# A change to a kernel

A Trainium2 kernel in Tile. Each change is traced through the code before it is run; then its result is given, and at the end why.

## The inputs

From the reference program:

~~~python
D_MODEL = 1024
BATCH = 1
SEQ = 256
DEPTH = 2
CHUNK = 64
N_MIXERS = 2
N_GLA_LAYERS = (DEPTH + 1) // 2
N_LRU_LAYERS = DEPTH // 2
EPS = 1e-6
GLA_HEADS = 4
GLA_DK = D_MODEL // 2 // GLA_HEADS
GLA_DV = D_MODEL // GLA_HEADS
GLA_QK = GLA_HEADS * GLA_DK
GLA_VD = GLA_HEADS * GLA_DV
GLA_GATE_RANK = 16
GLA_GATE_TAU = 16.0
GLA_IN = 2 * GLA_QK + 2 * GLA_VD + GLA_GATE_RANK
LRU_WIDTH = D_MODEL
LRU_BLOCKS = 4
LRU_BLOCK_W = LRU_WIDTH // LRU_BLOCKS
CONV_W = 4
LRU_C = 8.0
N_EXPERTS = 16
N_GROUPS = 4
EXPERTS_PER_GROUP = N_EXPERTS // N_GROUPS
TOP_K = 2
D_EXPERT = 512
kernel_name = "hybrid_gla_rglru_grouped_moe_adaln"
_drawn_inputs = setup_inputs
def setup_inputs(seed: int = 0) -> dict:
    key = jax.random.key(seed)
    ks = iter(jax.random.split(key, 40))
    f32 = jnp.float32
    def nrm(shape, scale):
        return jax.random.normal(next(ks), shape, f32) * scale
    def gain(shape):
        return 1.0 + nrm(shape, 0.05)
    D = D_MODEL
    p = {}
    p["x"] = nrm((BATCH, SEQ, D), 1.0)
    p["c"] = nrm((BATCH, D), 1.0)
    p["gla_w_in"] = nrm((N_GLA_LAYERS, D, GLA_IN), D ** -0.5)
    p["gla_w_gate_up"] = nrm((N_GLA_LAYERS, GLA_GATE_RANK, GLA_QK), GLA_GATE_RANK ** -0.5)
    p["gla_b_gate"] = nrm((N_GLA_LAYERS, GLA_QK), 0.1)
    p["gla_norm_g"] = gain((N_GLA_LAYERS, GLA_DV))
    p["gla_w_out"] = nrm((N_GLA_LAYERS, GLA_VD, D), GLA_VD ** -0.5)
    p["lru_w_in"] = nrm((N_LRU_LAYERS, D, 2 * LRU_WIDTH), D ** -0.5)
    p["lru_conv_w"] = nrm((N_LRU_LAYERS, CONV_W, LRU_WIDTH), CONV_W ** -0.5)
    p["lru_conv_b"] = nrm((N_LRU_LAYERS, LRU_WIDTH), 0.02)
    p["lru_w_r"] = nrm((N_LRU_LAYERS, LRU_BLOCKS, LRU_BLOCK_W, LRU_BLOCK_W), LRU_BLOCK_W ** -0.5)
    p["lru_b_r"] = nrm((N_LRU_LAYERS, LRU_BLOCKS, LRU_BLOCK_W), 0.02)
    p["lru_w_i"] = nrm((N_LRU_LAYERS, LRU_BLOCKS, LRU_BLOCK_W, LRU_BLOCK_W), LRU_BLOCK_W ** -0.5)
    p["lru_b_i"] = nrm((N_LRU_LAYERS, LRU_BLOCKS, LRU_BLOCK_W), 0.02)
    u = jax.random.uniform(next(ks), (N_LRU_LAYERS, LRU_WIDTH), f32, 0.9, 0.999)
    a_base = u ** (1.0 / LRU_C)
    p["lru_lambda"] = jnp.log(a_base) - jnp.log1p(-a_base)
    p["lru_w_out"] = nrm((N_LRU_LAYERS, LRU_WIDTH, D), LRU_WIDTH ** -0.5)
    p["router_w"] = nrm((D, N_EXPERTS), D ** -0.5)
    p["router_bias"] = nrm((N_EXPERTS,), 0.01)
    p["moe_w_gate"] = nrm((DEPTH, N_EXPERTS, D, D_EXPERT), D ** -0.5)
    p["moe_w_up"] = nrm((DEPTH, N_EXPERTS, D, D_EXPERT), D ** -0.5)
    p["moe_w_down"] = nrm((DEPTH, N_EXPERTS, D_EXPERT, D), D_EXPERT ** -0.5)
    p["norm_mix_g"] = gain((DEPTH, D))
    p["norm_ffn_g"] = gain((DEPTH, D))
    p["ada_w"] = nrm((DEPTH, D, 6 * D), 0.5 * D ** -0.5)
    p["ada_b"] = nrm((DEPTH, 6 * D), 0.02)
    p["final_norm_g"] = gain((D,))
    return p
def setup_inputs(seed=0):
    import zlib
    import numpy as np
    out = dict(_drawn_inputs(seed))
    spreads = {}
    factors = {'lru_conv_b': 2.69, 'lru_b_r': 64.0, 'lru_b_i': 8.0}
    for name, (base, spread) in spreads.items():
        noise = np.random.default_rng([zlib.crc32(name.encode()), seed]).standard_normal(out[name].shape)
        drawn = base * np.exp(spread * noise) if base else spread * noise
        out[name] = __import__('jax').numpy.asarray(drawn.astype(out[name].dtype))
    for name, factor in factors.items():
        out[name] = (out[name] * factor).astype(out[name].dtype)
    return out
~~~

## The kernel

This version passes the check below. Parts that the changes do not touch are left out, as marked.

~~~python
from contextlib import ExitStack
import concourse.bass as bass
import concourse.tile as tile
from concourse import mybir
from concourse.bass import ds
F32 = mybir.dt.float32
I32 = mybir.dt.int32
AF = mybir.ActivationFunctionType
OP = mybir.AluOpType
AX = mybir.AxisListType
PSUM = bass.MemoryType.PSUM
P = 128
D = 1024
S = 256
NM = S // P
DE = 512
NE = 16
NG = 4
EPS = 1e-6
BIG = 1e30
FAR = 4096.0
UNITS = [
# ... lines 23 to 25 left out
    [("r", 1, 3), ("r", 8, 1)],
    [("r", 2, 3), ("r", 9, 1)],
    [("r", 3, 2), ("r", 4, 2)],
    [("r", 5, 2), ("r", 6, 2)],
    [("r", 7, 2), ("r", 10, 1), ("r", 11, 1)],
# ... lines 31 to 47 stand in the diff
    def get(self, name):
        assert self.names[self.at] == name, (self.names[self.at], name)
        self.ahead(self.at + self.look)
        t = self.tiles[self.at]
        self.tiles[self.at] = None
        self.at += 1
        return t
def trunk(ctx, tc, I, out):
# ... lines 56 to 79 stand in the diff
    after = cst.tile([P, P], F32, name="after")
    strict = cst.tile([P, P], F32, name="strict")
    chunk = cst.tile([P, 2], F32, name="chunk")
    iot = cst.tile([P, P], F32, name="iot")
    pid = cst.tile([P, 1], F32, name="pid")
    G.iota(iot, pattern=[[1, P]], base=0, channel_multiplier=0, allow_small_or_imprecise_dtypes=True)
    G.iota(pid, pattern=[[0, 1]], base=0, channel_multiplier=1, allow_small_or_imprecise_dtypes=True)
    V.memset(ones, 1.0)
    V.tensor_scalar(ident, iot, pid, None, op0=OP.is_equal)
    V.tensor_scalar(strict, iot, pid, None, op0=OP.is_gt)
# ... lines 90 to 92 left out
    V.tensor_scalar(after, iot, pid, None, op0=OP.is_lt)
    V.memset(after[64:128, 0:64], 0.0)
    half = cst.tile([P, 16], F32, name="half")
    V.memset(half, -0.5)
    utab = cst.tile([P, 8], F32, name="utab")
    G.iota(utab, pattern=[[P, 8]], base=0, channel_multiplier=0, allow_small_or_imprecise_dtypes=True)
    putab = cst.tile([P, 8], F32, name="putab")
    V.tensor_scalar(putab, utab, pid, None, op0=OP.add)
# ... lines 101 to 114 stand in the diff
    G.dma_start(rw.rearrange("p (h j) e -> p h (j e)", j=4), I["router_w"].rearrange("(h p j) e -> p h (j e)", p=P, j=4))
    rows = cst.tile([1, NE], F32, name="rows")
    G.dma_start(rows, I["router_bias"].rearrange("(o e) -> o e", o=1))
    cvr = cst.tile([64, P], F32, name="cvr")
    G.dma_start(cvr[0:32], I["lru_conv_w"][0].rearrange("j (c p) -> (j c) p", p=P))
    G.dma_start(cvr[32:40], I["lru_conv_b"][0].rearrange("(c p) -> c p", p=P))
    G.dma_start(cvr[40:48], I["lru_b_r"][0].rearrange("b (c p) -> (b c) p", p=P))
    G.dma_start(cvr[48:56], I["lru_b_i"][0].rearrange("b (c p) -> (b c) p", p=P))
    G.dma_start(cvr[56:64], I["lru_lambda"][0].rearrange("(c p) -> c p", p=P))
# ... lines 124 to 128 left out
    rb = cst.tile([P, NE], F32, name="rb")
    ps = bank()
# ... lines 131 to 155 left out
    def moe_piece(l, name, kind, i, s):
        src = I[name][l]
# ... lines 158 to 172 left out
    def plan(l, text):
        for n in text.split():
            if n[0] == "a":
                stream.add("a", *ada_pieces(l, int(n[1]), int(n[2])))
            elif n[0] == "A":
                stream.add("a", *ada_pieces(1, int(n[1]), int(n[2])))
            elif n[0] == "i":
                w = (gw_in, lw_in)[l]
                stream.add("i", k_piece(w, 0, int(n[1]) * 512), k_piece(w, 1, int(n[1]) * 512))
            elif n == "r":
                stream.add("r", gate_piece(I["lru_w_r"][0]), gate_piece(I["lru_w_i"][0]))
            elif n == "o":
# ... lines 185 to 205 stand in the diff
                A.copy(d, ps)
# ... lines 207 to 278 stand in the diff
            T.matmul(ps, hT[:, k, m * P:(m + 1) * P], w[k // 4][:, k % 4, :], start=k == 0, stop=k == 7)
        return ps
    def get2():
        return [stream.get("i").rearrange("p (j n) -> p j n", j=4) for _ in range(2)]
    def gla(h, hT):
        ps = bank()
        for k in range(8):
            T.matmul(ps[0:16, 0:S], wa[:, k, :], hT[:, k, :], start=k == 0, stop=k == 7)
        alr = sm.tile([17, S], F32, name="alr", bufs=1)
        V.memset(alr, 1.0)
        V.tensor_copy(alr[0:16], ps[0:16, 0:S])
        wgu = s2("wgu")[0:17]
        G.dma_start(wgu[0:16], I["gla_w_gate_up"][0])
# ... lines 292 to 298 stand in the diff
        for m in range(NM):
            A.copy(v[:, m, 0:512], tok_proj(hT, m, w))
        for m in range(NM):
            ps = bank()
            T.matmul(ps, alr[:, m * P:(m + 1) * P], wgu, start=True, stop=True)
            A.activation(ed[:, m], ps, AF.Abs)
            A.activation(ed[:, m], ed[:, m], AF.Exp, scale=-1.0)
            A.activation(ed[:, m], ed[:, m], AF.Ln, bias=1.0)
            V.scalar_tensor_tensor(la[:, m], ps, 0.0, ed[:, m], op0=OP.min, op1=OP.subtract)
# ... lines 308 to 323 left out
        for m in range(NM):
            ps = tok_proj(hT, m, w)
            for c in range(2):
                V.scalar_tensor_tensor(kd[:, 2 * m + c], ps, chunk[:, c:c + 1], ed[:, m], op0=OP.mult, op1=OP.mult)
        fill(2)
        qT = mid("qT").rearrange("p (h t) -> p h t", h=4)
        w = get2()
        for hd in range(4):
            ps = bank()
# ... lines 333 to 340 stand in the diff
                ps = bank()
                for hh in range(2):
                    hd = 2 * h2 + hh
                    T.matmul(ps[:, hh * 256:(hh + 1) * 256], kd[:, c, hd * P:(hd + 1) * P],
                             v[:, c // 2, hd * 256:(hd + 1) * 256], start=True, stop=True)
                for hh in range(2):
                    hd = 2 * h2 + hh
                    if c == 0:
                        V.tensor_copy(St[c][:, hd], ps[:, hh * 256:(hh + 1) * 256])
                    else:
                        V.scalar_tensor_tensor(St[c][:, hd], St[c - 1][:, hd], gam[:, hd * 4 + c:hd * 4 + c + 1],
                                               ps[:, hh * 256:(hh + 1) * 256], op0=OP.mult, op1=OP.add)
        ngB = sm.tile([P, 256], F32, name="ngB", bufs=1)
# ... lines 354 to 360 stand in the diff
                ps = tok_proj(hT, m, w)
                d = sg[:, m, hf * 512:(hf + 1) * 512]
                A.activation(d, ps, AF.Silu)
                d3 = d.rearrange("p (h n) -> p h n", h=2)
                V.tensor_mul(d3, d3, ngB[:, None, :].to_broadcast([P, 2, 256]))
# ... lines 366 to 372 stand in the diff
            junk = s2("tmp")
            for hd in range(4):
                o = pso[hd // 2][:, (hd % 2) * 256:(hd % 2 + 1) * 256]
                for c in range(2):
                    T.matmul(o[64 * c:64 * c + 64], qT[:, hd, m * P + 64 * c:m * P + 64 * c + 64], St[2 * m + c][:, hd],
                             start=True, stop=True)
# ... lines 379 to 390 stand in the diff
                for j in range(4):
                    k = 4 * b + j
                    T.transpose(ps[:, j * P:(j + 1) * P], sg[:, m, k * P:(k + 1) * P], ident)
                (A.copy if b == 0 else V.tensor_copy)(
                    oT[:, 4 * b:4 * b + 4, m * P:(m + 1) * P], ps.rearrange("p (j t) -> p j t", j=4))
        return oT
    def lru_consts():
        cv = cst.tile([P, 64], F32, name="cv")
        ps = bank()
# ... lines 400 to 407 left out
        A.activation(e, e, AF.Exp, scale=-1.0)
        V.tensor_scalar(s, e, 2.0, None, op0=OP.add)
# ... lines 410 to 412 left out
        V.tensor_scalar(t, q, 2.0 / 17.0, 2.0 / 15.0, op0=OP.mult, op1=OP.add)
        for n in (13, 11, 9, 7, 5, 3, 1):
            V.tensor_mul(t, t, q)
            V.tensor_scalar(t, t, 2.0 / n, None, op0=OP.add)
        V.tensor_mul(t, t, s)
        V.tensor_scalar(q, lam, -1.0, 0.0, op0=OP.mult, op1=OP.max)
        V.tensor_add(t, t, q)
        sp = cst.tile([P, 2, 8], F32, name="sp")
        V.tensor_scalar(sp[:, 0], t, -8.0, None, op0=OP.mult)
# ... lines 422 to 431 stand in the diff
                T.matmul(ps[:, 0:S], w[k // 4][:, k % 4, ct * P:(ct + 1) * P], hT[:, k, :], start=k == 0, stop=k == 7)
            return ps[:, 0:S]
        for cc in range(2):
# ... lines 435 to 452 stand in the diff
                    c = 2 * b + jt
                    ps = bank()
                    for it in range(2):
                        T.matmul(ps[:, 0:S], wg[:, 2 * b + it, jt * P:(jt + 1) * P], xc[:, 2 * b + it, :],
                                 start=it == 0, stop=it == 1)
                    A.activation(dst[:, c], ps[:, 0:S], AF.Sigmoid, bias=cv[:, off + c:off + c + 1])
# ... lines 459 to 465 left out
        fill(2)
        for c in range(8):
            A.activation(r[:, c], r[:, c], AF.Exp, scale=sp[:, 0, c:c + 1])
        for c in range(0, 8, 4):
            A.activation(th[:, c:c + 4], th[:, c:c + 4], AF.Sqrt)
        for c in range(0, 8, 4):
            q = slice(c, c + 4)
            G.tensor_tensor(ig[:, q], ig[:, q], xc[:, q], op=OP.mult)
            V.scalar_tensor_tensor(th[:, q], r[:, q], 1.0, th[:, q], op0=OP.add, op1=OP.mult)
# ... lines 475 to 590 stand in the diff
                for j in range(4):
                    for m in range(NM):
                        hv = h[:, m, :].rearrange("t (b p j) -> t b j p", b=2, j=4)
                        T.matmul(ps[:, j * P:(j + 1) * P], hv[:, b, j, :], oh[:, m], start=m == 0, stop=m == 1)
# ... lines 595 to 600 stand in the diff
            V.tensor_add(wt[:, 0], wt[:, 0], wt[:, 1])
            return wt[:, 0]
        def groups(unit):
            w = min(n for _, _, n in unit)
            w = {1: 1, 2: 2, 4: 4}[w]
            res, at = [], 0
            for i, (_, _, n) in enumerate(unit):
                for q in range(0, n, w):
                    res.append((i, (at + q) * 32, w * 32))
# ... lines 610 to 620 left out
        def down_proj(unit, aT):
            ps = [bank(), bank()]
            for s in range(2):
                w = [stream.get("u").rearrange("p (j n) -> p j n", j=2) for _ in unit]
                for j in range(2):
                    k = 2 * s + j
                    for hf in range(2):
                        for i, p0, n in groups(unit):
                            T.matmul(ps[hf][p0:p0 + n], aT[:, k, p0:p0 + n], w[i][:, j, hf * 512:(hf + 1) * 512],
                                     start=k == 0, stop=k == 3)
            return ps
        def scatter(y, wt):
            for m in range(NM):
                for hf in range(2):
                    sl = slice(hf * 512, (hf + 1) * 512)
# ... lines 636 to 646 stand in the diff
            pu = up_proj(unit, xg)
            act = s2("act")
# ... lines 649 to 655 stand in the diff
            for k in range(4):
                T.transpose(ps[:, k * P:(k + 1) * P], av[:, k // 2, k % 2, :], ident)
            aT = s2("aT").rearrange("p (k t) -> p k t", k=4)
            A.copy(aT, ps.rearrange("p (k t) -> p k t", k=4))
            py = down_proj(unit, aT)
            for hf in range(2):
                sl = slice(hf * 512, (hf + 1) * 512)
                V.tensor_mul(y[:, sl], py[hf], g2[:, sl])
            pend = (y, wt)
            y = yn
        scatter(*pend)
        flag = nc.values_load(R["flag"][0:1, 0:1], min_val=0, max_val=1)
        with tc.If(flag > 0):
# ... lines 669 to 712 stand in the diff
    h, hT = norm_mod(g, s)
# ... lines 714 to 746 stand in the diff
        "router_bias", "moe_w_gate", "moe_w_up", "moe_w_down", "norm_mix_g", "norm_ffn_g", "ada_w", "ada_b",
        "final_norm_g"]
def kernel(**inputs):
    import numpy as np
# ... lines 751 to 763 left out
~~~

## The check

Each version is built for the chip and then run in the instruction-level simulator with its race detector on. The run must end, and the outputs must be finite and agree with the reference within bounds. A version can fail by a data race, a semaphore race, a deadlock, NaN or inf, wrong values, a read of memory that it has not written, or a refusal by the build. The simulator fills memory that was never written with NaN and refuses most reads of bytes that still belong to an earlier tile. Tile gives a tile its slot at its first write; tiles of one tag take their slots in the order in which the code first writes them, while other ready work may be reordered; a deadlock over slots is found when the kernel is built. The race detector takes semaphore waits and drains, with what follows from them, as order. Queue order serves between TensorE's matmuls and transposes, except in the row-tile case below; on another engine it does not order a compute instruction's write after an earlier compute instruction's read, whatever the distance. It also counts as data races, when nothing orders them, two engines on one PSUM bank and 32-partition quadrant, reads included; two matmuls from different row tiles of one tiling mode into one bank and quadrant; and two Pool instructions in which different Q7 cores both read or both write the same 16 partitions, the cores being counted from each operand's start partition. A wait on an engine's compute instruction covers its earlier compute instructions. Most reads of SBUF or PSUM bytes last written under another tensor's name are refused, padding included.

## Change 1, to the kernel above

~~~diff
--- before.py
+++ after.py
@@ -31,17 +31,20 @@
 ]
 NS = 4
 ND = NE - NS
-RING = 12
+SLOTS = 15
 class Stream:
     def __init__(self, pool, look):
         self.pool, self.look = pool, look
         self.fns, self.names, self.tiles = [], [], []
         self.at = 0
+        self.also = {}
     def add(self, name, *fns):
         self.fns.extend(fns)
         self.names.extend([name] * len(fns))
     def ahead(self, n):
         while len(self.tiles) < min(n, len(self.fns)):
+            if len(self.tiles) in self.also:
+                self.also.pop(len(self.tiles))()
             t = self.pool.tile([P, 2048], F32, name="w")
             self.fns[len(self.tiles)](t)
             self.tiles.append(t)
@@ -56,24 +59,22 @@
     nc = tc.nc
     V, A, G, T = nc.vector, nc.scalar, nc.gpsimd, nc.tensor
     cst = ctx.enter_context(tc.tile_pool(name="cst", bufs=1))
-    ring = ctx.enter_context(tc.tile_pool(name="ring", bufs=RING))
+    ring = ctx.enter_context(tc.tile_pool(name="ring", bufs=SLOTS))
     wk = ctx.enter_context(tc.tile_pool(name="wk", bufs=1))
     sm = ctx.enter_context(tc.tile_pool(name="sm", bufs=2))
     pp = ctx.enter_context(tc.tile_pool(name="pp", bufs=8, space=PSUM))
-    stream = Stream(ring, RING)
+    stream = Stream(ring, SLOTS - 4)
     def bank():
         return pp.tile([P, 512], F32, name="ps")
     def big(name):
-        return wk.tile([P, 2080], F32, name="big", tag="big", bufs=4)
+        return ring.tile([P, 2048], F32, name="w")
     def mid(name):
-        return wk.tile([P, 1024], F32, name="mid", tag="mid", bufs=4)
+        return wk.tile([P, 1024], F32, name="mid", tag="mid", bufs=3)
     def s2(name):
-        return sm.tile([P, 512], F32, name="s2", tag="s2", bufs=5)
+        return sm.tile([P, 512], F32, name="s2", tag="s2", bufs=6)
     x = cst.tile([P, NM, D], F32, name="x")
     cond = cst.tile([P, 8], F32, name="cond")
-    G.dma_start(cond, I["c"].rearrange("b (p j) -> p (b j)", j=8))
-    for m in range(NM):
-        A.dma_start(x[:, m, :], I["x"][0, m * P:(m + 1) * P, :])
+    nc.sync.dma_start(cond, I["c"].rearrange("b (p j) -> p (b j)", j=8))
     A.activation(cond, cond, AF.Silu)
     ident = cst.tile([P, P], F32, name="ident")
     ones = cst.tile([P, P], F32, name="ones")
@@ -101,14 +102,19 @@
     desc = cst.tile([P, 16], F32, name="desc")
     V.tensor_scalar(desc, iot[:, 0:16], -1.0, 16.0, op0=OP.mult, op1=OP.add)
     rtab = cst.tile([P, 3, ND], F32, name="rtab")
-    be = cst.tile([P, NE], F32, name="be")
-    ce = cst.tile([P, NE], F32, name="ce")
+    bc = cst.tile([P, 2, NE], F32, name="bc")
+    be, ce = bc[:, 0], bc[:, 1]
+    bc0 = cst.tile([P, 2, NE], F32, name="bc0")
+    V.memset(bc0, 0.0)
     for u, unit in enumerate(UNITS):
         at = 0
         for kind, i, n in unit:
             b, c = (be[:, i:i + 1], ce[:, i:i + 1]) if kind == "s" else (rtab[:, 0, i:i + 1], rtab[:, 1, i:i + 1])
             G.memset(b, float(u * P + at * 32))
             G.memset(c, float(n * 32))
+            if kind == "s":
+                G.memset(bc0[:, 0, i:i + 1], float(u * P + at * 32))
+                G.memset(bc0[:, 1, i:i + 1], float(n * 32))
             at += n
     G.iota(rtab[:, 2, :], pattern=[[1, ND]], base=NS, channel_multiplier=0, allow_small_or_imprecise_dtypes=True)
     rw = cst.tile([P, 8, NE], F32, name="rw")
@@ -185,21 +191,30 @@
                 stream.add("o", *[row_piece(I[("gla_w_out", "lru_w_out")[l]][0], q) for q in range(4)])
             else:
                 stream.add("u", *moe_pieces(l, UNITS[int(n[1])]))
-    plan(0, "a10 a11 a00 a01 i2 i3 a20 i1 a21 a40 i0 a41 i4 a30 a31 i5 a50 a51 o u0 u1 u2 u3 u4 u5 u6 A10 A11 A00 A01 u7")
-    plan(1, "i2 i3 a20 r a21 a40 i0 a41 a30 i1 a31 a50 o a51 u0 u1 u2 u3 u4 u5 u6 u7")
-    def bcast_row(src, dst):
-        r = mid("nrow")[0:1]
+    def load_x():
+        for m in range(NM):
+            nc.sync.dma_start(x[:, m, :], I["x"][0, m * P:(m + 1) * P, :])
+    stream.also[4] = load_x
+    plan(0, "a10 a11 a00 a01 i2 i3 a20 i1 a21 a40 i0 a41 a30 i4 a31 a50 i5 a51 A10 A11 A00 A01 o u0 u1 u2 u3 u4 u5 u6 u7")
+    plan(1, "i2 i3 a20 r a21 a40 i0 a41 a30 i1 a31 a50 a51 o u0 u1 u2 u3 u4 u5 u6 u7")
+    def bcast_row(src):
+        r = s2("row")[0:1]
         G.dma_start(r, src.rearrange("(o n) -> o n", o=1))
-        for hf in range(2):
-            ps = bank()
-            T.matmul(ps, ones[0:1, :], r[:, hf * 512:(hf + 1) * 512], start=True, stop=True)
-            A.copy(dst[:, hf * 512:(hf + 1) * 512], ps)
+        ps = bank()
+        T.matmul(ps, ones[0:1, :], r, start=True, stop=True)
+        d = s2("gain")
+        A.copy(d, ps)
+        return d
     jobs, owed = [], []
+    zb = cst.tile([P, 512], F32, name="zb")
+    V.memset(zb, 0.0)
     def ada(l, which, dst, gain=None):
         jobs.extend((l, which, hf, dst, gain) for hf in range(2))
     def settle():
         while owed:
             acc, d, gain = owed.pop(0)
+            if gain is not None:
+                gain = bcast_row(gain)
             ps = bank()
             T.matmul(ps, ones, acc, start=True, stop=True)
             if gain is None:
@@ -207,72 +222,88 @@
             else:
                 V.scalar_tensor_tensor(d, ps, 1.0, gain, op0=OP.add, op1=OP.mult)
     def fill(n=1):
-        settle()
         for _ in range(min(n, len(jobs))):
             l, which, hf, dst, gain = jobs.pop(0)
             sl = slice(hf * 512, (hf + 1) * 512)
             acc = s2("acc")
             col = which * D + hf * 512
-            ab = s2("ab")[0:1]
-            G.dma_start(ab, I["ada_b"][l:l + 1, col:col + 512])
+            G.dma_start(zb[0:1], I["ada_b"][l:l + 1, col:col + 512])
             for hh in range(2):
                 w = stream.get("a").rearrange("p (j n) -> p j n", j=4)
                 for j in range(4):
                     k = hh * 4 + j
-                    if k == 0:
-                        V.tensor_scalar(acc, w[:, j], cond[:, 0:1], None, op0=OP.mult)
-                    else:
-                        V.scalar_tensor_tensor(acc, w[:, j], cond[:, k:k + 1], acc, op0=OP.mult, op1=OP.add)
-            G.tensor_tensor(acc[0:1], acc[0:1], ab, op=OP.add)
-            owed.append((acc, dst[:, sl], gain[:, sl] if gain is not None else None))
+                    V.scalar_tensor_tensor(acc, w[:, j], cond[:, k:k + 1], acc if k else zb, op0=OP.mult, op1=OP.add)
+            settle()
+            owed.append((acc, dst[:, sl], gain[sl] if gain is not None else None))
     def drain():
         while jobs:
             fill()
         settle()
     def scale_shift(l, i):
-        gB = mid("gB")
-        bcast_row(I["norm_mix_g" if i == 0 else "norm_ffn_g"][l], gB)
-        g = wk.tile([P, D], F32, name="gsc")
-        s = wk.tile([P, D], F32, name="gsh")
-        ada(l, 3 * i + 1, g, gB)
+        g = wk.tile([P, D], F32, name="gsc", bufs=2)
+        s = wk.tile([P, D], F32, name="gsh", bufs=2)
+        ada(l, 3 * i + 1, g, I["norm_mix_g" if i == 0 else "norm_ffn_g"][l])
         ada(l, 3 * i, s)
         return g, s
     def gate_vec(l, i):
         g = wk.tile([P, D], F32, name="gate", bufs=2)
         ada(l, 3 * i + 2, g)
         return g
-    def rstd_of(src, ss, n, width):
-        V.tensor_scalar(ss, ss, 1.0 / width, EPS, op0=OP.mult, op1=OP.add)
-        G.tensor_tensor(ss, ss, half[:, 0:n], op=OP.pow)
+    def stats(m):
+        ss = sm.tile([P, 2], F32, name="ss")
+        junk = s2("junk")
+        for hf in range(2):
+            A.activation(junk, x[:, m, hf * 512:(hf + 1) * 512], AF.Square, scale=1.0 / 32.0,
+                         accum_out=ss[:, hf:hf + 1])
+        r = sm.tile([P, 1], F32, name="rstd")
+        V.scalar_tensor_tensor(r, ss[:, 0:1], EPS, ss[:, 1:2], op0=OP.add, op1=OP.add)
+        G.tensor_tensor(r, r, half[:, 0:1], op=OP.pow)
+        return r
+    def new_h():
+        return wk.tile([P, NM, D], F32, name="h"), wk.tile([P, 8, S], F32, name="hT")
+    def modulate(h, m, r, g, s):
+        for hf in range(2):
+            sl = slice(hf * 512, (hf + 1) * 512)
+            V.scalar_tensor_tensor(h[:, m, sl], x[:, m, sl], r, g[:, sl], op0=OP.mult, op1=OP.mult)
+            V.tensor_add(h[:, m, sl], h[:, m, sl], s[:, sl])
+    def turn_h(h, hT, m):
+        hv = h[:, m, :].rearrange("t (b p j) -> t b j p", b=2, j=4)
+        for b in range(2):
+            ps = bank()
+            for j in range(4):
+                T.transpose(ps[:, j * P:(j + 1) * P], hv[:, b, j, :], ident)
+            (A.copy if b == 0 else V.tensor_copy)(
+                hT[:, 4 * b:4 * b + 4, m * P:(m + 1) * P], ps.rearrange("p (j t) -> p j t", j=4))
     def norm_mod(g, s):
-        h = wk.tile([P, NM, D], F32, name="h")
-        hT = wk.tile([P, 8, S], F32, name="hT")
-        for m in range(NM):
-            ss = sm.tile([P, 1], F32, name="ss")
-            A.activation(h[:, m, :], x[:, m, :], AF.Square, accum_out=ss)
-            rstd_of(None, ss, 1, D)
-            V.scalar_tensor_tensor(h[:, m, :], x[:, m, :], ss, g, op0=OP.mult, op1=OP.mult)
-            V.tensor_add(h[:, m, :], h[:, m, :], s)
-            hv = h[:, m, :].rearrange("t (b p j) -> t b j p", b=2, j=4)
-            for b in range(2):
-                ps = bank()
-                for j in range(4):
-                    T.transpose(ps[:, j * P:(j + 1) * P], hv[:, b, j, :], ident)
-                (A.copy if b == 0 else V.tensor_copy)(
-                    hT[:, 4 * b:4 * b + 4, m * P:(m + 1) * P], ps.rearrange("p (j t) -> p j t", j=4))
+        h, hT = new_h()
+        for m in range(NM):
+            modulate(h, m, stats(m), g, s)
+            turn_h(h, hT, m)
         return h, hT
-    def out_proj(yT, gate):
+    def out_route(yT, gate, g, s):
         w = [stream.get("o").rearrange("p (j n) -> p j n", j=2) for _ in range(4)]
-        for m in range(NM):
-            for hf in range(2):
-                sl = slice(hf * 512, (hf + 1) * 512)
-                ps = bank()
-                for k in range(8):
-                    T.matmul(ps, yT[:, k, m * P:(m + 1) * P], w[k // 2][:, k % 2, sl], start=k == 0, stop=k == 7)
-                tmp = s2("tmp")
-                V.tensor_mul(tmp, ps, gate[:, sl])
-                V.tensor_add(x[:, m, sl], x[:, m, sl], tmp)
-            settle()
+        stream.look = SLOTS - 2
+        h, hT = new_h()
+        R = route_begin()
+        def part(m, hf):
+            sl = slice(hf * 512, (hf + 1) * 512)
+            ps = bank()
+            for k in range(8):
+                T.matmul(ps, yT[:, k, m * P:(m + 1) * P], w[k // 2][:, k % 2, sl], start=k == 0, stop=k == 7)
+            tmp = s2("tmp")
+            V.tensor_mul(tmp, ps, gate[:, sl])
+            V.tensor_add(x[:, m, sl], x[:, m, sl], tmp)
+        part(0, 0)
+        part(0, 1)
+        modulate(h, 0, stats(0), g, s)
+        part(1, 0)
+        turn_h(h, hT, 0)
+        route_tile(R, hT, 0)
+        part(1, 1)
+        modulate(h, 1, stats(1), g, s)
+        turn_h(h, hT, 1)
+        route_tile(R, hT, 1)
+        return h, hT, R
     def tok_proj(hT, m, w):
         ps = bank()
         for k in range(8):
@@ -292,7 +323,7 @@
         G.dma_start(wgu[16:17], I["gla_b_gate"])
         ng = s2("ngr")[0:1, 0:256]
         G.dma_start(ng, I["gla_norm_g"])
-        v = big("v").rearrange("p n -> p n")[:, 0:2048].rearrange("p (m n) -> p m n", m=2)
+        v = big("v").rearrange("p (m n) -> p m n", m=2)
         la = mid("la").rearrange("p (m n) -> p m n", m=2)
         ed = mid("ed").rearrange("p (m n) -> p m n", m=2)
         w = get2()
@@ -333,8 +364,8 @@
             for k in range(8):
                 T.matmul(ps[:, 0:S], w[k // 4][:, k % 4, hd * P:(hd + 1) * P], hT[:, k, :], start=k == 0, stop=k == 7)
             A.activation(qT[:, hd], ps[:, 0:S], AF.Copy, scale=128.0 ** -0.5)
-        fill()
-        Sb = [big("S")[:, 0:2048].rearrange("p (c n) -> p c n", c=2) for _ in range(2)]
+        fill(2)
+        Sb = [big("S").rearrange("p (c n) -> p c n", c=2) for _ in range(2)]
         St = [Sb[c // 2][:, c % 2].rearrange("p (h n) -> p h n", h=4) for c in range(4)]
         for c in range(4):
             for h2 in range(2):
@@ -354,7 +385,7 @@
         ps = bank()
         T.matmul(ps[:, 0:256], ones[0:1, :], ng, start=True, stop=True)
         A.copy(ngB, ps[:, 0:256])
-        sg = big("sg")[:, 0:2048].rearrange("p (m n) -> p m n", m=2)
+        sg = big("sg").rearrange("p (m n) -> p m n", m=2)
         def g_part(hf):
             w = get2()
             for m in range(NM):
@@ -366,7 +397,7 @@
         g_part(0)
         fill(2)
         g_part(1)
-        fill(2)
+        fill(1)
         for m in range(NM):
             pso = [bank(), bank()]
             ss = sm.tile([P, 4], F32, name="ss4")
@@ -379,12 +410,13 @@
             for hd in range(4):
                 o = pso[hd // 2][:, (hd % 2) * 256:(hd % 2 + 1) * 256]
                 A.activation(junk[:, 0:256], o, AF.Square, accum_out=ss[:, hd:hd + 1])
-            rstd_of(None, ss, 4, 256)
+            V.tensor_scalar(ss, ss, 1.0 / 256.0, EPS, op0=OP.mult, op1=OP.add)
+            G.tensor_tensor(ss, ss, half[:, 0:4], op=OP.pow)
             for hd in range(4):
                 o = pso[hd // 2][:, (hd % 2) * 256:(hd % 2 + 1) * 256]
                 d = sg[:, m, hd * 256:(hd + 1) * 256]
                 V.scalar_tensor_tensor(d, o, ss[:, hd:hd + 1], d, op0=OP.mult, op1=OP.mult)
-        oT = big("oT")[:, 0:2048].rearrange("p (k t) -> p k t", k=8)
+        oT = big("oT").rearrange("p (k t) -> p k t", k=8)
         for m in range(NM):
             for b in range(2):
                 ps = bank()
@@ -422,10 +454,8 @@
         V.tensor_scalar(sp[:, 1], t, 4.0, None, op0=OP.mult)
         return cv, sp
     def lru(h, hT, cv, sp):
-        xpb = big("xp")
-        xp = xpb.rearrange("p (c t) -> p c t", c=8)
-        xc = big("xc")[:, 0:2048].rearrange("p (c t) -> p c t", c=8)
-        V.memset(xp[:, :, 0:3], 0.0)
+        xp = big("xp").rearrange("p (c t) -> p c t", c=8)
+        xc = big("xc").rearrange("p (c t) -> p c t", c=8)
         def chan(w, ct):
             ps = bank()
             for k in range(8):
@@ -435,18 +465,17 @@
             w = get2()
             for ct in range(4):
                 c = 4 * cc + ct
-                A.copy(xp[:, c, 3:3 + S], chan(w, ct))
-                V.tensor_scalar(xc[:, c], xp[:, c, 0:S], cv[:, c:c + 1], cv[:, 32 + c:33 + c], op0=OP.mult, op1=OP.add)
+                A.copy(xp[:, c], chan(w, ct))
+                V.tensor_scalar(xc[:, c], xp[:, c], cv[:, 24 + c:25 + c], cv[:, 32 + c:33 + c], op0=OP.mult, op1=OP.add)
                 for j in range(1, 4):
-                    V.scalar_tensor_tensor(xc[:, c], xp[:, c, j:j + S], cv[:, 8 * j + c:8 * j + c + 1], xc[:, c],
-                                           op0=OP.mult, op1=OP.add)
+                    V.scalar_tensor_tensor(xc[:, c, j:], xp[:, c, 0:S - j], cv[:, 24 - 8 * j + c:25 - 8 * j + c],
+                                           xc[:, c, j:], op0=OP.mult, op1=OP.add)
         fill()
         wr = stream.get("r").rearrange("p (b n) -> p b n", b=8)
         wi = stream.get("r").rearrange("p (b n) -> p b n", b=8)
-        r = big("r")[:, 0:2048].rearrange("p (c t) -> p c t", c=8)
-        ig = xpb[:, 0:2048].rearrange("p (c t) -> p c t", c=8)
-        th = big("th")[:, 0:2048].rearrange("p (c t) -> p c t", c=8)
-        gb = h.rearrange("p m (j t) -> p (m j) t", j=4)
+        r = big("r").rearrange("p (c t) -> p c t", c=8)
+        ig = xp
+        th = big("th").rearrange("p (c t) -> p c t", c=8)
         def gates(wg, dst, off):
             for b in range(4):
                 for jt in range(2):
@@ -475,116 +504,116 @@
             V.tensor_mul(th[:, q], th[:, q], ig[:, q])
         for c in range(8):
             V.tensor_tensor_scan(xc[:, c], r[:, c], th[:, c], 0.0, OP.mult, OP.add)
+        gb = big("gb").rearrange("p (c t) -> p c t", c=8)
         for cc in range(2):
             w = get2()
             for ct in range(4):
                 c = 4 * cc + ct
                 A.activation(gb[:, c], chan(w, ct), AF.Gelu_apprx_tanh)
-            fill(2)
+            fill(2 + cc)
         for c in range(0, 8, 4):
             V.tensor_mul(gb[:, c:c + 4], xc[:, c:c + 4], gb[:, c:c + 4])
         return gb
-    def route(l, hT):
+    def rt(name, *shape):
+        return sm.tile([P, *shape], F32, name="r_" + name, bufs=1)
+    def route_begin():
+        A.activation(rt("pre", 1), half[:, 0:1], AF.Sigmoid)
+        return dict(sc=rt("sc", NM, NE), oh=rt("oh", NM, 2, NE), ohs=rt("ohs", NM, NE), wv=rt("wv", NM, 2), ps=bank())
+    def route_tile(R, hT, m):
         ps = bank()
-        for m in range(NM):
-            for k in range(8):
-                T.matmul(ps[:, m * NE:(m + 1) * NE], hT[:, k, m * P:(m + 1) * P], rw[:, k, :], start=k == 0, stop=k == 7)
-        def t(name, *shape):
-            return sm.tile([P, *shape], F32, name="r_" + name, bufs=1)
-        sc, sel = t("sc", NM, NE), t("sel", NM, NE)
-        A.activation(sc.rearrange("p m e -> p (m e)"), ps[:, 0:NM * NE], AF.Sigmoid)
-        V.tensor_add(sel, sc, rb[:, None, :].to_broadcast([P, NM, NE]))
-        s4 = sel.rearrange("p m (g k) -> p (m g) k", k=4)
-        pr, gs = t("pr", NM * NG, 6), t("gs", NM, NG)
+        for k in range(8):
+            T.matmul(ps[:, 0:NE], hT[:, k, m * P:(m + 1) * P], rw[:, k, :], start=k == 0, stop=k == 7)
+        sc, oh, ohs, wv = R["sc"][:, m], R["oh"][:, m], R["ohs"][:, m], R["wv"][:, m]
+        sel, pr, gs, goh = rt("sel", NE), rt("pr", NG, 6), rt("gs", NG), rt("goh", NG)
+        A.activation(sc, ps[:, 0:NE], AF.Sigmoid)
+        V.tensor_add(sel, sc, rb)
+        s4 = sel.rearrange("p (g k) -> p g k", k=4)
         V.tensor_add(pr[:, :, 0:3], s4[:, :, 0:3], s4[:, :, 1:4])
         V.tensor_add(pr[:, :, 3:5], s4[:, :, 0:2], s4[:, :, 2:4])
         V.tensor_add(pr[:, :, 5:6], s4[:, :, 0:1], s4[:, :, 3:4])
-        V.tensor_reduce(gs.rearrange("p m g -> p (m g)"), pr, axis=AX.X, op=OP.max)
-        def first_max(src, n, dst, name):
-            mx = t("mx" + name, NM)
+        V.tensor_reduce(gs, pr, axis=AX.X, op=OP.max)
+        def first_max(src, n, dst):
+            mx = rt("mx", 1)
             V.tensor_reduce(mx, src, axis=AX.X, op=OP.max)
-            V.tensor_tensor(dst, src, mx[:, :, None].to_broadcast([P, NM, n]), op=OP.is_equal)
-            V.tensor_mul(dst, dst, desc[:, None, 16 - n:16].to_broadcast([P, NM, n]))
+            V.scalar_tensor_tensor(dst, src, mx, desc[:, 16 - n:16], op0=OP.is_equal, op1=OP.mult)
             V.tensor_reduce(mx, dst, axis=AX.X, op=OP.max)
-            V.tensor_tensor(dst, dst, mx[:, :, None].to_broadcast([P, NM, n]), op=OP.is_equal)
-        goh = t("goh", NM, NG)
-        first_max(gs, NG, goh, "g")
+            V.tensor_scalar(dst, dst, mx, None, op0=OP.is_equal)
+        first_max(gs, NG, goh)
         V.tensor_scalar(goh, goh, BIG, -BIG, op0=OP.mult, op1=OP.add)
-        V.tensor_tensor(s4, s4, goh.rearrange("p m g -> p (m g)")[:, :, None].to_broadcast([P, NM * NG, 4]), op=OP.add)
-        oh = t("oh", 2, NM, NE)
-        first_max(sel, NE, oh[:, 0], "a")
+        V.tensor_tensor(s4, s4, goh[:, :, None].to_broadcast([P, NG, 4]), op=OP.add)
+        first_max(sel, NE, oh[:, 0])
         V.scalar_tensor_tensor(sel, oh[:, 0], -4.0 * BIG, sel, op0=OP.mult, op1=OP.add)
-        first_max(sel, NE, oh[:, 1], "b")
-        ohs = t("ohs", NM, NE)
+        first_max(sel, NE, oh[:, 1])
         V.tensor_add(ohs, oh[:, 0], oh[:, 1])
-        ps = bank()
-        T.matmul(ps[:, 0:NE], strict, ohs[:, 0], start=True, stop=True)
-        T.matmul(ps[:, NE:2 * NE], ones, ohs[:, 0], start=True, stop=False)
-        T.matmul(ps[:, NE:2 * NE], strict, ohs[:, 1], start=False, stop=True)
-        T.matmul(ps[:, 2 * NE:3 * NE], ones, ohs[:, 0], start=True, stop=False)
-        T.matmul(ps[:, 2 * NE:3 * NE], ones, ohs[:, 1], start=False, stop=True)
-        pw, wv, den = t("pw", 2, NM, NE), t("wv", 2, NM), t("den", NM)
-        for c in range(2):
-            V.tensor_mul(pw[:, c], oh[:, c], sc)
-        V.tensor_reduce(wv.rearrange("p c m -> p (c m)"), pw.rearrange("p c m e -> p (c m) e"), axis=AX.X, op=OP.add)
-        V.tensor_add(den, wv[:, 0], wv[:, 1])
-        V.reciprocal(den, den)
-        V.tensor_mul(wv, wv, den[:, None, :].to_broadcast([P, 2, NM]))
-        cnt = t("cnt", 3, NE)
-        V.tensor_copy(cnt.rearrange("p a e -> p (a e)"), ps[:, 0:3 * NE])
-        key, cmp, rank = t("key", ND), t("cmp", ND, ND), t("rank", ND)
-        V.scalar_tensor_tensor(key, cnt[:, 2, NS:], 16.0, desc[:, NS:], op0=OP.mult, op1=OP.add)
+        ps = R["ps"]
+        if m == 0:
+            T.matmul(ps[:, 0:NE], strict, R["ohs"][:, 0], start=True, stop=True)
+        else:
+            T.matmul(ps[:, NE:2 * NE], ones, R["ohs"][:, 0], start=True, stop=False)
+            T.matmul(ps[:, NE:2 * NE], strict, R["ohs"][:, 1], start=False, stop=True)
+            T.matmul(ps[:, 2 * NE:3 * NE], ones, R["ohs"][:, 0], start=True, stop=False)
+            T.matmul(ps[:, 2 * NE:3 * NE], ones, R["ohs"][:, 1], start=False, stop=True)
+    def slots(R, tab, name):
+        pos = R["ps"][:, 0:2 * NE].rearrange("p (m e) -> p m e", m=NM)
+        ov, sl = rt("ov" + name, NM, NE), rt("sl", NM, NE)
+        pw, sv, su = rt("pw", NM, 2, NE), rt("sv" + name, NM * 2), rt("su" + name, NM * 2, 8)
+        V.tensor_tensor(ov, pos, tab[:, 1, None, :].to_broadcast([P, NM, NE]), op=OP.is_ge)
+        V.tensor_tensor(sl, pos, tab[:, 0, None, :].to_broadcast([P, NM, NE]), op=OP.add)
+        V.scalar_tensor_tensor(sl, ov, FAR, sl, op0=OP.mult, op1=OP.add)
+        V.tensor_tensor(pw, R["oh"], sl[:, :, None, :].to_broadcast([P, NM, 2, NE]), op=OP.mult)
+        V.tensor_reduce(sv, pw.rearrange("p m c e -> p (m c) e"), axis=AX.X, op=OP.add)
+        V.tensor_tensor(su, sv[:, :, None].to_broadcast([P, 4, 8]), utab[:, None, :].to_broadcast([P, 4, 8]),
+                        op=OP.subtract)
+        return ov, sv, su
+    def route_end(l, R):
+        cnt = rt("cnt", NE)
+        V.tensor_copy(cnt, R["ps"][:, 2 * NE:3 * NE])
+        key, cmp, rank = rt("key", ND), rt("cmp", ND, ND), rt("rank", ND)
+        V.scalar_tensor_tensor(key, cnt[:, NS:], 16.0, desc[:, NS:], op0=OP.mult, op1=OP.add)
         V.tensor_tensor(cmp, key[:, None, :].to_broadcast([P, ND, ND]), key[:, :, None].to_broadcast([P, ND, ND]),
                         op=OP.is_gt)
         V.tensor_reduce(rank, cmp, axis=AX.X, op=OP.add)
         V.tensor_tensor(cmp, rank[:, :, None].to_broadcast([P, ND, ND]),
                         iot[:, None, 0:ND].to_broadcast([P, ND, ND]), op=OP.is_equal)
-        prod = t("prod", ND, ND)
-        for i, dst in ((0, be), (1, ce)):
-            V.tensor_mul(prod, cmp, rtab[:, i, None, :].to_broadcast([P, ND, ND]))
-            V.tensor_reduce(dst[:, NS:], prod, axis=AX.X, op=OP.add)
+        prod, ordf = rt("prod", ND, ND), rt("ordf", ND)
         V.tensor_mul(prod, cmp.rearrange("p e r -> p r e"), rtab[:, 2, None, :].to_broadcast([P, ND, ND]))
-        ordf = t("ordf", ND)
         V.tensor_reduce(ordf, prod, axis=AX.X, op=OP.add)
         ordi = sm.tile([1, ND], I32, name="r_ordi")
         V.tensor_copy(ordi, ordf[0:1])
         order[l] = ordi
-        sl, ov = t("sl", NM, NE), t("ov", NM, NE)
-        V.tensor_add(sl, cnt[:, 0:2], be[:, None, :].to_broadcast([P, NM, NE]))
-        V.tensor_tensor(ov, cnt[:, 0:2], ce[:, None, :].to_broadcast([P, NM, NE]), op=OP.is_ge)
-        V.scalar_tensor_tensor(sl, ov, FAR, sl, op0=OP.mult, op1=OP.add)
-        sv = t("sv", 2, NM)
-        for c in range(2):
-            V.tensor_mul(pw[:, c], oh[:, c], sl)
-        V.tensor_reduce(sv.rearrange("p c m -> p (c m)"), pw.rearrange("p c m e -> p (c m) e"), axis=AX.X, op=OP.add)
-        su = t("su", 4, 8)
-        V.tensor_tensor(su, sv.rearrange("p c m -> p (c m)")[:, :, None].to_broadcast([P, 4, 8]),
-                        utab[:, None, :].to_broadcast([P, 4, 8]), op=OP.subtract)
-        fl = t("fl", 2)
-        ovf = t("ovf", NE)
-        V.tensor_tensor(ovf, cnt[:, 2], ce, op=OP.is_gt)
-        V.tensor_reduce(fl[:, 0:1], ovf, axis=AX.X, op=OP.max)
+        for i, dst in ((0, be), (1, ce)):
+            V.tensor_mul(prod, cmp, rtab[:, i, None, :].to_broadcast([P, ND, ND]))
+            V.tensor_reduce(dst[:, NS:], prod, axis=AX.X, op=OP.add)
+        ov, sv, su = slots(R, bc, "")
+        pw, den, wv = rt("pw", NM, 2, NE), rt("den", NM), R["wv"]
+        V.tensor_tensor(pw, R["oh"], R["sc"][:, :, None, :].to_broadcast([P, NM, 2, NE]), op=OP.mult)
+        V.tensor_reduce(wv.rearrange("p m c -> p (m c)"), pw.rearrange("p m c e -> p (m c) e"), axis=AX.X, op=OP.add)
+        V.tensor_add(den, wv[:, :, 0], wv[:, :, 1])
+        V.reciprocal(den, den)
+        V.tensor_mul(wv, wv, den[:, :, None].to_broadcast([P, NM, 2]))
+        ovf, fl = rt("ovf", NE), rt("fl", 1)
+        V.tensor_tensor(ovf, cnt, ce, op=OP.is_gt)
+        V.tensor_reduce(fl, ovf, axis=AX.X, op=OP.max)
         fli = sm.tile([1, 1], I32, name="r_fli")
         V.tensor_copy(fli, fl[0:1, 0:1])
         dg = mid("dg").rearrange("p (q t) -> p q t", q=8)
         for q in range(8):
-            src = (sv if q < 4 else wv)[:, (q // 2) % 2, q % 2:q % 2 + 1]
+            c, m = (q // 2) % 2, q % 2
+            src = sv[:, 2 * m + c:2 * m + c + 1] if q < 4 else wv[:, m, c:c + 1]
             V.tensor_scalar(dg[:, q], ident, src, None, op0=OP.mult)
         sr = mid("sr")
         for q in range(2):
             ps = bank()
             T.matmul(ps, ones, dg[:, 4 * q:4 * q + 4].rearrange("p q t -> p (q t)"), start=True, stop=True)
             A.copy(sr[:, q * 512:(q + 1) * 512], ps)
-        return dict(oh=oh, wv=wv, ov=ov, su=su, sr=sr.rearrange("p (q t) -> p q t", q=4), flag=fli)
-    def moe(l, h, hT, g2, mids=None):
-        R = route(l, hT)
-        su, sr = R["su"], R["sr"]
-        def prepare(u):
+        R.update(ov=ov, su=su, sr=sr.rearrange("p (q t) -> p q t", q=4), flag=fli)
+    def moe(l, h, hT, R, g2):
+        def prepare(u, su):
             xy = big("xy")
             oh = sm.tile([P, NM, P], F32, name="onehot")
             for m in range(NM):
-                V.tensor_scalar(oh[:, m], iot, su[:, m, u:u + 1], None, op0=OP.is_equal)
-                V.scalar_tensor_tensor(oh[:, m], iot, su[:, 2 + m, u:u + 1], oh[:, m], op0=OP.is_equal, op1=OP.add)
+                V.tensor_scalar(oh[:, m], iot, su[:, 2 * m, u:u + 1], None, op0=OP.is_equal)
+                V.scalar_tensor_tensor(oh[:, m], iot, su[:, 2 * m + 1, u:u + 1], oh[:, m], op0=OP.is_equal, op1=OP.add)
             xg = xy[:, 0:D].rearrange("p (j t) -> p j t", j=8)
             for b in range(2):
                 ps = bank()
@@ -595,6 +624,7 @@
                 A.copy(xg[:, 4 * b:4 * b + 4].rearrange("p j t -> p (j t)"), ps)
             return xg, xy[:, D:2 * D]
         def weigh(u):
+            sr = R["sr"]
             wt = s2("wt").rearrange("p (c t) -> p c t", c=2)
             for c in range(2):
                 V.scalar_tensor_tensor(wt[:, c], sr[:, c], putab[:, u:u + 1], sr[:, 2 + c], op0=OP.is_equal, op1=OP.mult)
@@ -636,11 +666,10 @@
                     ps = bank()
                     T.matmul(ps, wt[:, m * P:(m + 1) * P], y[:, sl], start=True, stop=True)
                     V.tensor_add(x[:, m, sl], x[:, m, sl], ps)
-        xg, y = prepare(0)
+        xg, y = prepare(0, slots(R, bc0, "0")[2])
+        route_end(l, R)
         pend = None
         for u, unit in enumerate(UNITS):
-            if mids and u in mids:
-                mids[u]()
             pg = up_proj(unit, xg)
             if pend:
                 scatter(*pend)
@@ -649,7 +678,7 @@
             A.activation(act, pg, AF.Silu)
             V.tensor_mul(act, act, pu)
             if u + 1 < len(UNITS):
-                xg, yn = prepare(u + 1)
+                xg, yn = prepare(u + 1, R["su"])
             wt = weigh(u)
             ps = bank()
             av = act.rearrange("t (b p j) -> t b j p", b=2, j=2)
@@ -669,44 +698,54 @@
             co = sm.tile([P, NM, NE], F32, name="o_co", bufs=1)
             c2 = sm.tile([P, NM, NE], F32, name="o_c2", bufs=1)
             for m in range(NM):
-                V.tensor_scalar(co[:, m], R["oh"][:, 0, m], R["wv"][:, 0, m:m + 1], None, op0=OP.mult)
-                V.scalar_tensor_tensor(c2[:, m], R["oh"][:, 1, m], R["wv"][:, 1, m:m + 1], co[:, m],
+                V.tensor_scalar(co[:, m], R["oh"][:, m, 0], R["wv"][:, m, 0:1], None, op0=OP.mult)
+                V.scalar_tensor_tensor(c2[:, m], R["oh"][:, m, 1], R["wv"][:, m, 1:2], co[:, m],
                                        op0=OP.mult, op1=OP.add)
             V.tensor_mul(co, c2, R["ov"])
             with tc.For_i(0, NE, 1) as e:
-                def load(name, n, j):
-                    ws = []
-                    for q in range(2):
-                        t = big("ow")[:, 0:2048]
-                        nc.sync.dma_start(t, I[name][l][ds(e, 1), q * n:(q + 1) * n, :]
-                                          .rearrange("o (p j) n -> (o p) (j n)", j=j))
-                        ws.append(t.rearrange("p (j n) -> p j n", j=j))
-                    return ws
+                def load(name, n, j, q):
+                    t = wk.tile([P, NM, D], F32, name="h").rearrange("p m n -> p (m n)")
+                    nc.sync.dma_start(t, I[name][l][ds(e, 1), q * n:(q + 1) * n, :]
+                                      .rearrange("o (p j) n -> (o p) (j n)", j=j))
+                    return t.rearrange("p (j n) -> p j n", j=j)
                 cc = sm.tile([P, NM], F32, name="o_cc", bufs=1)
                 V.tensor_copy(cc[:, :, None], co[:, :, ds(e, 1)])
-                wg, wu = load("moe_w_gate", 512, 4), load("moe_w_up", 512, 4)
-                acts = []
+                pgu = []
+                for name in ("moe_w_gate", "moe_w_up"):
+                    pm = [bank() for _ in range(NM)]
+                    for q in range(2):
+                        w = load(name, 512, 4, q)
+                        for m in range(NM):
+                            for j in range(4):
+                                k = 4 * q + j
+                                T.matmul(pm[m], hT[:, k, m * P:(m + 1) * P], w[:, j], start=k == 0, stop=k == 7)
+                    pgu.append(pm)
+                aTs = []
                 for m in range(NM):
-                    pg, pu = tok_proj(hT, m, wg), tok_proj(hT, m, wu)
                     act = s2("act")
-                    A.activation(act, pg, AF.Silu)
-                    V.tensor_mul(act, act, pu)
-                    acts.append(act)
-                wd = load("moe_w_down", 256, 2)
-                for m in range(NM):
+                    A.activation(act, pgu[0][m], AF.Silu)
+                    V.tensor_mul(act, act, pgu[1][m])
                     ps = bank()
-                    av = acts[m].rearrange("t (b p j) -> t b j p", b=2, j=2)
+                    av = act.rearrange("t (b p j) -> t b j p", b=2, j=2)
                     for k in range(4):
                         T.transpose(ps[:, k * P:(k + 1) * P], av[:, k // 2, k % 2, :], ident)
                     aT = s2("aT").rearrange("p (k t) -> p k t", k=4)
                     A.copy(aT, ps.rearrange("p (k t) -> p k t", k=4))
+                    aTs.append(aT)
+                py = [[bank() for _ in range(2)] for _ in range(NM)]
+                for q in range(2):
+                    w = load("moe_w_down", 256, 2, q)
+                    for m in range(NM):
+                        for hf in range(2):
+                            for j in range(2):
+                                k = 2 * q + j
+                                T.matmul(py[m][hf], aTs[m][:, k], w[:, j, hf * 512:(hf + 1) * 512],
+                                         start=k == 0, stop=k == 3)
+                for m in range(NM):
                     for hf in range(2):
                         sl = slice(hf * 512, (hf + 1) * 512)
-                        py = bank()
-                        for k in range(4):
-                            T.matmul(py, aT[:, k], wd[k // 2][:, k % 2, sl], start=k == 0, stop=k == 3)
                         tmp = s2("tmp")
-                        V.scalar_tensor_tensor(tmp, py, cc[:, m:m + 1], g2[:, sl], op0=OP.mult, op1=OP.mult)
+                        V.scalar_tensor_tensor(tmp, py[m][hf], cc[:, m:m + 1], g2[:, sl], op0=OP.mult, op1=OP.mult)
                         V.tensor_add(x[:, m, sl], x[:, m, sl], tmp)
     g, s = scale_shift(0, 0)
     drain()
@@ -714,33 +753,28 @@
     g1 = gate_vec(0, 0)
     g, s = scale_shift(0, 1)
     g2 = gate_vec(0, 1)
+    gn, sn = scale_shift(1, 0)
     oT = gla(h, hT)
-    out_proj(oT, g1)
+    drain()
     cv, sp = lru_consts()
-    h, hT = norm_mod(g, s)
-    nxt = {}
-    def ahead():
-        nxt.update(gs=scale_shift(1, 0))
-        drain()
-    moe(0, h, hT, g2, {len(UNITS) - 1: ahead})
-    g, s = nxt["gs"]
-    h, hT = norm_mod(g, s)
+    h, hT, R = out_route(oT, g1, g, s)
+    moe(0, h, hT, R, g2)
+    stream.look = SLOTS - 4
+    h, hT = norm_mod(gn, sn)
     g1 = gate_vec(1, 0)
     g, s = scale_shift(1, 1)
     g2 = gate_vec(1, 1)
     yT = lru(h, hT, cv, sp)
-    out_proj(yT, g1)
     drain()
-    h, hT = norm_mod(g, s)
-    moe(1, h, hT, g2)
-    fg = mid("fg")
-    bcast_row(I["final_norm_g"], fg)
+    h, hT, R = out_route(yT, g1, g, s)
+    moe(1, h, hT, R, g2)
+    fg = [bcast_row(I["final_norm_g"][hf * 512:(hf + 1) * 512]) for hf in range(2)]
     o = mid("o"), mid("o")
     for m in range(NM):
-        ss = sm.tile([P, 1], F32, name="ss")
-        A.activation(o[m], x[:, m, :], AF.Square, accum_out=ss)
-        rstd_of(None, ss, 1, D)
-        V.scalar_tensor_tensor(o[m], x[:, m, :], ss, fg, op0=OP.mult, op1=OP.mult)
+        r = stats(m)
+        for hf in range(2):
+            sl = slice(hf * 512, (hf + 1) * 512)
+            V.scalar_tensor_tensor(o[m][:, sl], x[:, m, sl], r, fg[hf], op0=OP.mult, op1=OP.mult)
         (nc.sync if m == 0 else A).dma_start(out[0, m * P:(m + 1) * P, :], o[m])
 _INS = ["x", "c", "gla_w_in", "gla_w_gate_up", "gla_b_gate", "gla_norm_g", "gla_w_out", "lru_w_in", "lru_conv_w",
         "lru_conv_b", "lru_w_r", "lru_b_r", "lru_w_i", "lru_b_i", "lru_lambda", "lru_w_out", "router_w",
~~~

### Trace

1. Inventory in diff order.
- Ring: `RING` 12 becomes `SLOTS` 15, look is 11, and an `also` hook is added.
- Pools: `big` moves to the ring's tag `w`, `mid` goes 4 to 3, `s2` 5 to 6.
- Setup: `cond` and `x` load on the sync queue; `x` loads at stream index 4. `be`, `ce` become halves of `bc`; `bc0` is new.
- Plans: the `a`, `A`, `o` order changes. `bcast_row` now makes one half row.
- Ada: `zb` replaces `ab`; `settle` moves after the accumulation; `gsc`, `gsh` get two buffers.
- Norm: `stats`, `modulate`, `turn_h`, and `out_route`, which merges projection and routing.
- gla and lru: fill counts, the convolution without padding, `gb` in the ring.
- Routing: per-tile `route_tile`, `slots`, `route_end`; layouts become (m, c).
- Overflow loop: weights stream through tag `h`. The main sequence and final norm are rewritten.

2. Space. The old changed tags take 12×8192 + 4×8320 + 4×4096 + 5×2048 + 2×4096 = 166400 bytes per partition. The new ones take 15×8192 + 3×4096 + 6×2048 + 4×4096 + 2048 (`zb`) + 128 (`bc0`) = 166016. Routing temporaries roughly balance: `ov0`, `su0`, `sv0`, `rstd` come in; `cnt`, `sel`, `pr` and three `mx` shrink. The passing version's footprint is not exceeded by any visible amount.

3. Does the stream order still match the jobs? Layer 0 jobs are 10, 00 (drained), then 20, 40, 30, 50 and layer 1's 10, 00, two halves each. In gla: i2, i3, a20 (its fill is in lines left out), i1, fill(2) = a21 a40, i0, fill(2) = a41 a30, i4, fill(2) = a31 a50, i5, fill(1) = a51, then `drain()` = A10 A11 A00 A01, then `o`. The plan text is the same. In lru: i2 i3, a20, r, a21 a40, i0, a41 a30, i1, fill(3) = a31 a50 a51, `o`. It agrees, and both drains precede the read of `gate`.

4. Can the shared ring deadlock? After a get, 10 stream tiles are unconsumed with look 11. When gla writes `sg`, the live ones are 10 + 2 in `w` + two `S` + `sg` = 15; `v` was last read by earlier matmuls. The fourth `o` get holds 11 + 3 + `oT` = 15. In lru, `r` makes 10 + `wr`, `wi` + `xp`, `xc` + `r` = 15. The following `fill(2)` holds 11 + `ig`, `xc`, `r`, `th` = 15; its second get wants a sixteenth, but the first piece's readers need only `zb`, `cond` and `acc`, so it frees.

5. In moe the look is 13. When `xy(u+1)` is written, 12 stream tiles are unconsumed, `xy(u)` is live, and `xy(u-1)` is freed by a scatter coded earlier: 14. In `down_proj` the first get makes 13 + 2 = 15; a second waits for a consumed piece. Its matmuls need pieces already prefetched (three at most in the printed units) and nothing queued behind the blocked tile. The last unit writes no new `xy`. No cycle forms.

6. Are dynamic pieces prefetched before `order[l]` exists? After four `o` gets, 10 `u` pieces are out; the old look of 12 had 11 out at that point. `stream.look = SLOTS - 2` acts only at the next get, which comes after `route_end`. Closed.

7. Other tags. In code order, during a fill in gla `s2` holds at most `ng`, the owed `acc`, the new `acc`, `row` and `gain`: five of six. For `mid`, the old gla also kept `gB` until a later settle, so losing one buffer matches removing `gB`. A third `gsc` needs the first, whose last read was in `norm_mod`. Each closes.

8. `zb`: `V.memset(zb, 0.0)` writes all rows, then the DMA refreshes row 0 before each `acc if k else zb`. Partition 0 carries the bias and the ones-matmul sums it once. Tile orders the next DMA behind the read.

9. Values of the new norm and convolution. `scale=1.0 / 32.0` under Square divides by 1024; the two sums and EPS are added once, then pow. The convolution applies tap 3 unshifted, then `xc[:, c, j:]` adds `xp[:, c, 0:S - j]` times tap 3-j, which is the old padded sum. All of `xc` is written first.

10. Routing. `oh` is [P, m, c, e], `sv` index 2m+c; `prepare` reads `su` rows 2m and 2m+1; `dg` takes c = (q//2)%2, m = q%2, so `sr` keeps its order. `first_max` fuses equality and `desc` through a [P,1] scalar: for n=4, `desc[:, 12:16]` is 4..1. Does `bc0` misplace dynamic experts in unit 0? Base 0 and capacity 0 give `ov` = 1 and a slot of at least 4096, outside 0..127. That requires unit 0 to be static only, which lines 23 to 25 decide; those are left out.

11. PSUM bank `R["ps"]`. The m=0 group closes at once. At m=1 each `start=True` is followed directly by its own `start=False`. The Trainium skill's PSUM page says `first_mm` clears bits over the bank but not data, so columns 0:16 survive. Vector reads pair one PSUM input with one SBUF table, as that page demands. Tile serializes reads and matmuls of one bank. Patterns like [P, 2, 2, 16] need three free dims, within the operand layout on the SBUF page.

12. Overflow loop. `h` was last read in the last `prepare`, so its single slot is free; each load is consumed for both m before the next. `pm` holds four banks, `py` four, and the `pm` tiles are read before `py` is written. `hT` stays untouched. `fg` takes two `s2` slots, leaving room for `row` and `junk`. `x` is loaded by the first `ahead(11)`, before any read.

13. Forecast. The riskiest new access is the `big` tiles sharing the weight ring; it closes because every full ring holds a consumed piece whose readers depend only on tiles already placed. What remains are the left-out unit table and gla middle. A pass is expected.

Verdict before the run: it passes the check (chance of passing: 77 in 100).

### Result

The version passed the check.

## Why change 1 passed

A near version deadlocked:

~~~text
DeadlockException: Deadlock detected!
Tile w_2492 (needed by I-2468, BassTileConditionalBlock from kernel.py::697) is waiting for a slot of tag 'w' (without tag= or offset=, a tile's tag is its name) of pool 'ring' (bufs=15); only 12 of that tag's slots are held (by w_2336, w_2338, w_2340, w_2358, w_2360, w_2362, w_2396, w_2398, w_2400, w_2418, w_2420, w_2422), but this control-flow block can't start until as many are free as its body uses.
If the tiles on a line above must be live at the same time, raise bufs= for their tag or give some of them another tag.
  line 794, in kernel: with tile.TileContext(nc) as tc, ExitStack() as ctx:
~~~

From that version to this one:

~~~diff
--- before.py
+++ after.py
@@ -705,5 +705,5 @@
             with tc.For_i(0, NE, 1) as e:
                 def load(name, n, j, q):
-                    t = big("ow")
+                    t = wk.tile([P, NM, D], F32, name="h").rearrange("p m n -> p (m n)")
                     nc.sync.dma_start(t, I[name][l][ds(e, 1), q * n:(q + 1) * n, :]
                                       .rearrange("o (p j) n -> (o p) (j n)", j=j))
~~~

The easiest place to break is the overflow loop under `tc.If(flag > 0)`. The change turns `big` into `ring.tile([P, 2048], F32, name="w")`, the tag that also holds prefetched weights. Inside moe `stream.look = SLOTS - 2` is 13, so 12 unconsumed pieces remain after the last get. They are consumed only after the conditional block, so they cannot free before it: 15 - 12 leaves 3 slots.

The near version's `t = big("ow")` makes `load` draw on that tag, six times in the body (two halves for each of three weights). Its message gives the same count, 12 of 15 held. It also states the deciding rule: the block "can't start until as many are free as its body uses". Three were too few. The held pieces are likely layer 1's weights, prefetched during layer 0's moe.

The passing line takes the tile from `wk` under `name="h"`, whose one slot is free once the last `prepare` has read `h`. Each load is consumed before the next, so one rotating slot suffices, and the block no longer waits on the ring. The kernel before change 1 also used `big("ow")`, but there `big` had its own tag with four buffers in `wk`, which the stream never occupied.

On a chip. No chip run of this version is shown, and a pass in the simulator leaves that open.

The trace in hindsight. The forecast was right. Step 12 decided the place the near version breaks: "its single slot is free; each load is consumed for both m before the next". It did not set this against the conditional block's need for free slots at entry, and step 13's ring argument concerns straight-line code only, so the reason is partial. The recounts agree: 166400 and 166016 bytes, 10 pieces left at look 11 and 12 at look 13, full rings of 15. Steps 3, 10 and 13 rested on left-out lines (a fill in gla, the unit table). The pass settles the doubts on unit 0, the shared ring and the routing layout for the checker.

To carry over. When scratch tiles move into a ring that a prefetcher keeps filled, count the slots that prefetched tiles hold at the entry of each conditional block. Compare the remainder with what the block's body takes from that tag, since those tiles are consumed only after the block.
